# A change to a kernel

A Trainium2 kernel in raw Bass. Each change is traced through the code before it is run; then its result is given, and at the end why.

## The inputs

From the reference program:

~~~python
D_MODEL = 1024
BATCH = 1
SEQ = 1024
DEPTH = 1
DEC_BATCH = 1
DEC_SEQ = 512
PAST_LEN = 128
N_ATT_HEADS = 4
ATT_QK_DIM = 64
ATT_V_DIM = 2 * ATT_QK_DIM
ATT_QK_WIDTH = N_ATT_HEADS * 2 * ATT_QK_DIM
ATT_WIDTH = N_ATT_HEADS * ATT_V_DIM
Q_BLOCK = 128
REL_BUCKETS = 32
REL_MAX_DIST = 128
SSM_D_INNER = D_MODEL
SSM_HEAD_DIM = 64
SSM_HEADS = SSM_D_INNER // SSM_HEAD_DIM
SSM_GROUPS = 2
SSM_HEADS_PER_GROUP = SSM_HEADS // SSM_GROUPS
SSM_STATE = 64
SSM_CONV = 3
SSM_CHUNK = 128
CONV_CH = SSM_D_INNER + 2 * SSM_GROUPS * SSM_STATE
IN_WIDTH = 2 * ATT_QK_WIDTH + ATT_WIDTH + SSM_D_INNER + CONV_CH + 2 * SSM_HEADS
N_EXPERTS = 16
CAPACITY_FACTOR = 2
EXPERT_FF = D_MODEL
PLE_DIM = 256
EPS = 1e-6
kernel_name = 'hybrid_diffattn_ssd_ec_encoder'
~~~

The reference program's inputs, by name, type and shape:

~~~text
x_prompt: float32 [1, 1024, 1024]
x_sample: float32 [1, 512, 1024]
p_prompt: float32 [1, 1, 1024, 256]
p_sample: float32 [1, 1, 512, 256]
rel_bias: float32 [32, 8]
g_mix: float32 [1, 1024]
w_in: float32 [1, 1024, 3872]
conv_w: float32 [1, 3, 1280]
conv_b: float32 [1, 1280]
dt_bias: float32 [1, 2, 16]
a_log: float32 [1, 2, 16]
d_skip: float32 [1, 16]
g_ssm_norm: float32 [1, 1024]
lam_params: float32 [1, 4, 64]
g_subln: float32 [1, 128]
w_att_up: float32 [1, 512, 1024]
w_ssm_up: float32 [1, 1024, 1024]
w_gate: float32 [1, 1024, 2048]
b_gate: float32 [1, 2048]
w_out: float32 [1, 1024, 1024]
g_ffn: float32 [1, 1024]
w_router: float32 [1, 1024, 16]
w_exp_gate: float32 [1, 16, 1024, 1024]
w_exp_up: float32 [1, 16, 1024, 1024]
w_exp_down: float32 [1, 16, 1024, 1024]
w_ple_gate: float32 [1, 1024, 1024]
b_ple_gate: float32 [1, 1024]
w_ple_proj: float32 [1, 256, 1024]
g_final: float32 [1024]
~~~

## The kernel

This version passes the check below. Parts that the changes do not touch are left out, as marked.

~~~python
import math
from contextlib import ExitStack
import concourse.bass as bass
from concourse import mybir
from concourse.alu_op_type import AluOpType as ALU
F32 = mybir.dt.float32
F32R = mybir.dt.float32r
U32 = mybir.dt.uint32
ACT = mybir.ActivationFunctionType
X = mybir.AxisListType.X
P = 128
D = 1024
KT = D // P
T1, T2 = 1024, 512
T = T1 + T2
TT = T // P
TT1 = T1 // P
BLK = 512
NB = T // BLK
HEADS, QK, VD = 4, 64, 128
QKW, VW = HEADS * 2 * QK, HEADS * VD
SH, SP_, SG, SN = 16, 64, 2, 64
XBC = D + 2 * SG * SN
NE, CF = 16, 2
# ... lines 25 to 29 left out
WIN = 256
# ... lines 31 to 33 left out
    def __init__(self, eng, sem, base=0):
        self.eng, self.sem, self.base, self.n = eng, sem, base, 0
# ... lines 36 to 50 left out
    def sem(name):
        used.append(nc.alloc_semaphore(prefix + name))
        return used[-1]
# ... lines 54 to 67 left out
def turn_and_split(nc, rows, gain_row, ident, u_hi, u_lo, w_in, table, one_hot, w_raw, w_hi, w_lo, line):
    W = rows.shape[-1]
    K = W // P
    RING = 4
    WC = w_raw.shape[-1]
# ... lines 73 to 75 left out
        sb = lambda n, s, d=F32: ctx.enter_context(nc.sbuf_tensor("nu_" + n, s, d))
        sem = stage_semaphores(nc, ctx, "nu_")
        gain, idn, eps = sb("gain", [P, W]), sb("idn", [P, P]), sb("eps", [P, 1])
        xt, xn = sb("xt", [P, RING, W]), sb("xn", [P, 2, W])
        ssq, var, root, rstd, fix = (sb(n, [P, 2]) for n in ("ssq", "var", "root", "rstd", "fix"))
# ... lines 81 to 84 left out
        consts_in, set_up, x_in = sem("consts_in"), sem("set_up"), [sem("x_in%d" % r) for r in range(RING)]
# ... lines 86 to 172 left out
def project(nc, u_hi, u_lo, w_in, w_raw, w_hi, w_lo, line, ident, u_hi_d, u_lo_d, qkT_d, v_d, zgT_d, xbcT_d, dt_d, line_d, w_gate, gate_tiles, gw_raw, gw_hi, gw_lo):
    WC, RING = WIN, 6
# ... lines 175 to 193 left out
    with ExitStack() as ctx:
        sb = lambda n, s, d=F32: ctx.enter_context(nc.sbuf_tensor(n, s, d))
        sem = stage_semaphores(nc, ctx, "pj_")
# ... lines 197 to 301 left out
        def _(pe):
            def channels_first(u, s, g):
                pe.wait_ge(w_split, u + 3)
                for j in range(G_CH):
                    m, b = j // NB, j % NB
                    pe.wait_ge(ps_free, g + (j + 1))
                    terms = [(w, v, k) for w, v in ((w_hi, u_hi), (w_lo, u_hi), (w_hi, u_lo)) for k in range(KT)]
# ... lines 309 to 311 left out
            def tokens_first(u, s, g):
                pe.wait_ge(w_split, u + 3)
                for t in range(G_TOK):
                    pe.wait_ge(ps_free, g + (t + 1))
                    terms = [(v, w, k) for v, w in ((u_hi, w_hi), (u_hi, w_lo), (u_lo, w_hi)) for k in range(KT)]
# ... lines 317 to 319 left out
            def steps_of_tokens(u, s, g):
                pe.wait_ge(w_split, u + 3)
                for b in range(NB):
                    pe.wait_ge(ps_free, g + (b + 1))
                    toks = slice(b * BLK, (b + 1) * BLK)
                    terms = [(v, k) for v in (u_hi, u_lo) for k in range(KT)]
# ... lines 326 to 341 left out
def convolve(nc, u_hi, u_lo, w_gate, gate_tiles, w_raw, w_hi, w_lo, xbcT_d, taps_d, ident, xb_d, bcT_d, g_d, dt_d, dt_bias, a_log, tri_d, decay_d, wgt, etot):
# ... lines 343 to 346 left out
    UNITS = [(i, col, blk) for i, col in enumerate(gate_tiles) for blk in range(NB)]
    NG, NTL = len(UNITS), len(gate_tiles)
    LATE = 5
    STEPS = max(XT + LATE, NG)
    NC, H = TT, SH
    SERIES = [1.0 / n for n in (17, 15, 13, 11, 9, 7, 5, 3)]
    PREP = 3 + 5 + len(SERIES) - 1 + 5
    with ExitStack() as ctx:
        sb = lambda n, s, d=F32: ctx.enter_context(nc.sbuf_tensor("cv_" + n, s, d))
        sem = stage_semaphores(nc, ctx, "cv_")
        idn = sb("idn", [P, P])
        raw, mix, gated, nat = sb("raw", [P, 2, T]), sb("mix", [P, 2, T]), sb("gated", [P, 2, T]), sb("nat", [P, 2, TT, P])
        taps = sb("taps", [P, 2, 4])
        gst = sb("gst", [P, 2, BLK])
        tri, ones = sb("tri", [P, 4, P]), sb("ones", [P, P])
        dtb, alog, amp = sb("dtb", [P, 2 * H]), sb("alog", [P, 2 * H]), sb("amp", [P, 2 * H])
        dtr, mag, ex, num, sq, acc, dts, a_, acs, be, rest = (sb(n, [P, NC, 2 * H]) for n in ("dtr", "mag", "ex", "num", "sq", "acc", "dts", "a", "acs", "be", "rest"))
        aT, bTs = sb("aT", [P, 2, 3, P], F32R), sb("bTs", [P, 2, 3, P], F32R)
        ps = ctx.enter_context(nc.psum_tensor("cv_ps", [P, 2, 3 * BLK], F32))
        ps_g = ctx.enter_context(nc.psum_tensor("cv_ps_g", [P, 2, BLK], F32))
        idn_in, landed, step = sem("idn_in"), [sem("landed0"), sem("landed1")], sem("step")
# ... lines 368 to 370 left out
        consts_in, prep, prep_exp, sums_done, be_made = sem("consts_in"), sem("prep"), sem("prep_exp"), sem("sums_done"), sem("be_made")
# ... lines 372 to 494 left out
        def _(pe):
            for n in range(STEPS):
                s = n % 2
                if n < NG:
                    i, _, blk = UNITS[n]
                    toks = slice(blk * BLK, (blk + 1) * BLK)
# ... lines 501 to 504 left out
                    terms = [(w, u, k) for w, u in ((w_hi, u_hi), (w_hi, u_lo), (w_lo, u_hi)) for k in range(KT)]
# ... lines 506 to 544 left out
        def _(sp):
# ... lines 546 to 552 left out
            for n in range(STEPS):
                s = n % 2
                if n < NG:
# ... lines 556 to 559 left out
                    sp.dma_start(g_d[col // KT, col % KT, blk], gst[:, s]).then_inc(g_out[s], 16)
                if n == LATE + 2:
# ... lines 562 to 564 left out
                if 0 <= n - LATE < XT:
                    m = n - LATE
                    sp.wait_ge(copied, m + 1)
                    sp.dma_start(xb_out[:, :, m * P:(m + 1) * P], nat[:, m % 2]).then_inc(nat_out[m % 2], 16)
                    if m == XT - 1:
                        for half in range(2):
                            sp.dma_start(bcT_d[XT - 2 + half], gated[:, half]).then_inc(t_out, 16)
# ... lines 572 to 575 left out
                sp.wait_ge(g_out[s], 16 * (NG // 2))
def attend(nc, qkT_d, v_d, line_d, lam_params, ident, o_d):
    BW = 2 * T1 - P
    UNITS = [(head, g0, b, L) for head in range(HEADS) for g0, L in ((0, T1), (T1, T2)) for b in range(L // P)]
    NU, PER, LATE = len(UNITS), TT, 4
# ... lines 581 to 588 stand in the diff
        idn = sb("idn", [P, P])
        raw = sb("raw", [P, 2, T])
        q_hi, q_lo = sb("q_hi", [P, 2, T], F32R), sb("q_lo", [P, 2, T], F32R)
        k_hi, k_lo = sb("k_hi", [P, 2, T], F32R), sb("k_lo", [P, 2, T], F32R)
        v = sb("v", [P, 2, TT, P])
# ... lines 594 to 597 left out
        o = sb("o", [P, 2, TT, P])
        low, tot = sb("low", [P, 2, 2]), sb("tot", [P, 2, 2])
        inv, ratio = sb("inv", [P, LATE + 2, 2]), sb("ratio", [P, 2])
        lp, lprod, lsum, lexp, ldif, lam = sb("lp", [P, 4, QK]), sb("lprod", [P, 2, QK]), sb("lsum", [P, 2]), sb("lexp", [P, 2]), sb("ldif", [P, 1]), sb("lam", [P, 1])
# ... lines 602 to 610 stand in the diff
        pv_full, o_copied = sem("pv_full"), sem("o_copied")
# ... lines 612 to 660 stand in the diff
                    act.wait_ge(turned, j + 1)
                    if j >= 2:
                        act.wait_ge(pv_full, j - 1)
                    act.activation(aT[:, j % 2, 0:L], ps_t[:, 0:L], ACT.Copy).then_inc(aT_done, 1)
                if k >= LATE:
                    j = k - LATE
                    head, g0, b, L = UNITS[j]
                    act.wait_ge(pv_full, j + 1)
                    if j % PER == 0 and head >= 2:
                        act.wait_ge(o_stored[head % 2], 16 * (head // 2))
                    whole = inv[:, j % (LATE + 2), 0:1]
# ... lines 672 to 691 stand in the diff
                    if k % PER == 0:
                        dve.wait_ge(bias_landed[hs], 32 * (P // REP) * (head // 2 + 1))
                    at = (T1 - P) - b * P
                    if k >= 2:
                        dve.wait_ge(mixed, k - 1)
                    dve.wait_ge(sc_full, k + 1)
                    for m in range(2):
                        dve.tensor_tensor_reduce(S[:, k % 2, m, 0:L], ps_s[:, m, 0:L], bias[:, hs, m, at:at + L], 1.0, 3.0e38, ALU.add, ALU.min, low[:, k % 2, m:m + 1]).then_inc(least, 1)
                if 1 <= k < NU + 1:
# ... lines 701 to 703 left out
                    each = inv[:, j % (LATE + 2)]
                    if j >= LATE + 2:
                        dve.wait_ge(o_copied, j - LATE - 1)
                    dve.reciprocal(each, tot[:, z]).then_inc(inverted, 1)
                    dve.wait_ge(inverted, j + 1)
                    dve.scalar_tensor_tensor(out=ratio[:, z:z + 1], in0=each[:, 1:2], scalar=lam[:], in1=tot[:, z, 0:1], op0=ALU.mult, op1=ALU.mult).then_inc(weighed, 1)
                    if j >= 2:
                        dve.wait_ge(turned, j - 1)
                    dve.wait_ge(weighed, j + 1)
# ... lines 713 to 725 stand in the diff
                        keys = slice(g0 + c * BLK, g0 + (c + 1) * BLK)
                        for i, (q, kk) in enumerate(((q_hi, k_hi), (q_hi, k_lo), (q_lo, k_hi))):
                            for m in range(2):
                                rows = slice(QK * m, QK * (m + 1))
                                last = pe.matmul(ps_s[:, m, c * BLK:(c + 1) * BLK], q[rows, hs, q0:q0 + P], kk[rows, hs, keys], start=i == 0, stop=i == 2)
                    last.then_inc(sc_full, 1)
                if 2 <= k < NU + 2:
# ... lines 733 to 738 stand in the diff
                        last = pe.transpose(ps_t[:, c * P:(c + 1) * P], a[:, j % 2, c * P:(c + 1) * P], idn[:])
                    last.then_inc(turned, 1)
                if k >= 3:
# ... lines 742 to 747 stand in the diff
                        last = pe.matmul(ps_o[:, j % 2, 0:P], aT[:, j % 2, c * P:(c + 1) * P], v[:, head % 2, g0 // P + c], start=c == 0, stop=c == L // P - 1)
                    last.then_inc(pv_full, 1)
def triangles():
# ... lines 751 to 757 stand in the diff
    NG = H * SP_ // SG
    BT, CT = D // P, D // P + 1
    FAR = 1.0e30
    BOTH = 2 * H + 4
    FIRST, LAST = (0, TT1), (TT1 - 1, TT - 1)
    chunk_at = lambda n: NC - 1 - n
    with ExitStack() as ctx:
        sb = lambda n, s, d=F32: ctx.enter_context(nc.sbuf_tensor("sc_" + n, s, d))
        sem = stage_semaphores(nc, ctx, "sc_")
        tri, ones, idn, idr = sb("tri", [P, 4, P]), sb("ones", [P, P]), sb("idn", [P, P]), sb("idr", [P, P], F32R)
        far, pick = sb("far", [P, 2, P], F32R), sb("pick", [P, H])
        dsk = sb("dsk", [P, H])
        x_in = sb("x_in", [P, XR, D + P])
# ... lines 771 to 780 left out
        var = sb("var", [P, NC, P])
        ps = ctx.enter_context(nc.psum_tensor("sc_ps", [P, 8, BLK], F32))
        consts_in, ones_set, far_made, idr_made = sem("consts_in"), sem("ones_set"), sem("far_made"), sem("idr_made")
        picked, laid, bst_in, skip_made, sel_in = sem("picked"), sem("laid"), sem("bst_in"), sem("skip_made"), sem("sel_in")
        x_landed = [sem("x_landed%d" % r) for r in range(XR)]
        spread, st_full, kept, carry_step = sem("spread"), sem("st_full"), sem("kept"), sem("carry_step")
        bc_in, mv_in, z_in = ([sem(n + "0"), sem(n + "1")] for n in ("bc_in", "mv_in", "z_in"))
# ... lines 788 to 794 stand in the diff
        S_STATE, S_EA, S_CB, S_Y = 4, 4, 5, 6
        heads = lambda t: t.rearrange("p (h e) -> p h e", e=SP_)
        flat = lambda t: t.rearrange("p h i -> p (h i)")
        side = lambda d: slice(d * SN, (d + 1) * SN)
        a_hi_d, a_lo_d, b_hi_d, b_lo_d = (decay_d[i] for i in range(4))
        def carry(eng, chain, d, c, to):
            rate = etot[side(d), c, d * H:(d + 1) * H].unsqueeze(2).to_broadcast([SN, H, SP_])
# ... lines 802 to 809 left out
        def _(sp):
            sp.dma_start(x_in[:, 0], xb_d[0][:, 0:D + P]).then_inc(x_landed[0], 16)
            for out, src in ((idn[:], ident), (dsk[:], d_skip.to_broadcast([P, H])), (tri[:], tri_d)):
                sp.dma_start(out, src).then_inc(consts_in, 16)
            for c in range(1, XR):
                sp.dma_start(x_in[:, c], xb_d[c][:, 0:D + P]).then_inc(x_landed[c], 16)
            for a, b in ((0, 2 * H), (BOTH, P)):
                sp.dma_start(sel_raw[a:b], tri_d[0:1, 2].to_broadcast([b - a, P])).then_inc(sel_in, 16)
            for d, (row, side_of) in enumerate(((SN - 1, 1), (SN, 0))):
                at = 2 * H + 2 * d
                sp.dma_start(sel_raw[at:at + 2], tri_d[row:row + 1, side_of].to_broadcast([2, P])).then_inc(sel_in, 16)
            for c in range(XR, NC):
                sp.wait_ge(st_full, c - XR + 1)
                sp.dma_start(x_in[:, c % XR], xb_d[c][:, 0:D + P]).then_inc(x_landed[c % XR], 16)
# ... lines 824 to 829 left out
            for n in range(NC):
                c, s = chunk_at(n), n % 2
                if n >= XR:
                    sp.wait_ge(y_full, 2 * (n - XR) + 2)
                    sp.dma_start(x_in[:, c % XR, 0:D], xb_d[c][:, 0:D]).then_inc(x_landed[c % XR], 16)
                if n >= 2:
                    sp.wait_ge(cb_full, n - 1)
                    sp.wait_ge(scaled, QUADS * (n - 1))
                toks = slice(c * P, (c + 1) * P)
                sp.dma_start(bT[:, s], bcT_d[BT][:, toks].rearrange("(g n) j -> n g j", g=SG)).then_inc(bc_in[s], 16)
                for d in range(2):
                    sp.dma_start(C2[side(d), s], bcT_d[CT][:, toks].rearrange("(g n) i -> n g i", g=SG)).then_inc(bc_in[s], 16)
# ... lines 842 to 848 left out
                if n >= 2:
                    sp.wait_ge(y_read, 2 * (n - 1))
                    before = chunk_at(n - 2)
                    sp.dma_start(yT_d[:, :, before * P:(before + 1) * P], y[:, s]).then_inc(y_out[s], 16)
                sp.dma_start(zg[:, s], zgT_d[:, :, toks]).then_inc(z_in[s], 16)
# ... lines 854 to 863 left out
        def _(dve):
# ... lines 865 to 899 left out
            def scale_c(n, q):
# ... lines 901 to 905 left out
                hs = slice(q * HQ, (q + 1) * HQ)
                dve.tensor_tensor(wide[:, s, hs], ea[:, k % 2], C2[:, s, q // 2].unsqueeze(1).to_broadcast([P, HQ, P]), ALU.mult).then_inc(scaled, 1)
            def decays_times_cb(n, q):
# ... lines 909 to 914 left out
                dve.tensor_tensor(E[:, q], E[:, q], cbs[:, n % 2, q // 2].unsqueeze(1).to_broadcast([P, HQ, P]), ALU.mult).then_inc(m_ready, 1)
            def gate(n, g):
# ... lines 917 to 923 left out
                tiles = slice(g * KT // 2, (g + 1) * KT // 2)
                dve.tensor_tensor(flat(y[:, s, tiles]), ps[:, S_Y + u % 2], flat(zg[:, s, tiles]), ALU.mult).then_inc(y_read, 1)
            def read_squares(n):
                dve.wait_ge(ss_full, n + 1)
                dve.tensor_scalar(var[:, chunk_at(n)], ps[:, S_CB, SG * P:(SG + 1) * P], 1.0 / D, EPS, ALU.mult, ALU.add).then_inc(ss_read, 1)
# ... lines 929 to 946 left out
            read_squares(NC - 2)
            read_squares(NC - 1)
        @block.gpsimd
        def _(pool):
# ... lines 951 to 962 stand in the diff
            act.wait_ge(ones_set, 1)
            act.activation(bst[:].rearrange("p c d j -> p (c d j)"), ones[:, 0:1].to_broadcast([P, NC * 2 * P]), ACT.Copy, scale=0.0).then_inc(zeroed, 1)
            act.activation(mov[:].rearrange("p s i -> p (s i)"), ones[:, 0:1].to_broadcast([P, 2 * H * P]), ACT.Copy, scale=0.0).then_inc(zeroed, 1)
            def lay_rates():
                act.wait_ge(zeroed, 2)
                for d in range(2):
                    at = d * SN + 2 * H
                    act.activation(bst[at:at + 2, :, d], ones[at:at + 2].unsqueeze(1).to_broadcast([2, NC, P]), ACT.Copy)
            def lay_heads(s):
                act.wait_ge(picked, 1)
                for d in range(2):
                    rows = slice(d * SN, d * SN + 2 * H)
                    last = act.activation(mov[rows, s].rearrange("p (h i) -> p h i", i=P), pick[rows].unsqueeze(2).to_broadcast([2 * H, H, P]), ACT.Copy)
                last.then_inc(laid, 1)
            def lay_sides():
                act.wait_ge(consts_in, 48)
                act.activation(idr[:], idn[:], ACT.Copy).then_inc(idr_made, 1)
                act.wait_ge(sel_in, 64)
                act.activation(sel[:], sel_raw[:], ACT.Copy).then_inc(skip_made, 1)
            def scale_skip(h0, h1):
                for h in range(h0, h1):
                    last = act.activation(dskI[:, h], idn[:], ACT.Copy, scale=dsk[:, h:h + 1])
# ... lines 985 to 1001 left out
            def decays(n, q):
# ... lines 1003 to 1012 left out
                if k >= 2:
                    act.wait_ge(scaled, k - 1)
# ... lines 1015 to 1020 left out
            def square(n):
                act.wait_ge(y_read, 2 * n + 2)
                if n >= 2:
                    act.wait_ge(added_up, n - 1)
# ... lines 1025 to 1035 left out
        def _(pe):
# ... lines 1037 to 1057 left out
            def segments(n, q):
# ... lines 1059 to 1065 left out
                for d in range(2):
                    pe.matmul(ps[:, 2 * (k % 2) + d], bst[:, chunk_at(n), d], mov[:, s, cols], start=True, stop=False)
                    pe.matmul(ps[:, 2 * (k % 2) + d], idr[:], far[:, d].unsqueeze(1).to_broadcast([P, HQ, P]), start=False, stop=True).then_inc(seg_full, 1)
# ... lines 1069 to 1071 left out
            def outputs(n, q):
# ... lines 1073 to 1080 left out
                pe.wait_ge(scaled, QUADS * n + q + 1)
# ... lines 1082 to 1091 left out
            def sum_squares(n):
                pe.wait_ge(added_up, n + 1)
# ... lines 1094 to 1106 left out
            for n in range(NC):
                for q in range(QUADS):
# ... lines 1109 to 1112 left out
                        segments(n + 1, q - 2)
                    if q == 0 and n + 1 < NC:
                        c_times_b(n + 1)
                    if q == 2 and n >= 2:
# ... lines 1117 to 1123 stand in the diff
    UNITS = [(i, col, blk) for blk in range(NB) for i, col in enumerate(gate_tiles)]
    NG = len(UNITS)
    w_view = w_gate.rearrange("(k p) c -> p k c", p=P)
    with ExitStack() as ctx:
        sb = lambda n, s, d=F32: ctx.enter_context(nc.sbuf_tensor("no_" + n, s, d))
        sem = stage_semaphores(nc, ctx, "no_")
        gain, idn, eps = sb("gain", [P, VW]), sb("idn", [P, P]), sb("eps", [P, 1])
# ... lines 1131 to 1137 stand in the diff
        ps = ctx.enter_context(nc.psum_tensor("no_ps", [P, 2, K, P], F32))
        ps_g = ctx.enter_context(nc.psum_tensor("no_ps_g", [P, 2, BLK], F32))
        consts_in, set_up, x_in = sem("consts_in"), sem("set_up"), [sem("x_in%d" % r) for r in range(RING)]
        squared, rooted, newton, normed, turned = (sem(n) for n in ("squared", "rooted", "newton", "normed", "turned"))
        hi_done, lo_done, stored = sem("hi_done"), sem("lo_done"), [sem("stored0"), sem("stored1")]
        u_hi_in, u_lo_in = [sem("u_hi_in%d" % b) for b in range(NB)], [sem("u_lo_in%d" % b) for b in range(NB)]
# ... lines 1144 to 1147 left out
        def _(pool):
            pool.dma_start(gain[:].rearrange("p (r c) -> p r c", c=G), gain_row.unsqueeze(1).to_broadcast([P, HEADS, G])).then_inc(consts_in, 16)
            pool.dma_start(idn[:], ident).then_inc(consts_in, 16)
            for n in range(RING):
                pool.dma_start(xt[:, n], o_rows[n]).then_inc(x_in[n], 16)
            for n in range(TT):
                if n + RING < TT:
                    pool.wait_ge(normed, n + 1)
                    pool.dma_start(xt[:, n % RING], o_rows[n + RING]).then_inc(x_in[n % RING], 16)
                pool.wait_ge(lo_done, n + 1)
                for part, out in ((hi, hi_d), (lo, lo_d)):
# ... lines 1159 to 1162 left out
        def _(act):
            def squares(n):
                s, r = n % 2, n % RING
                act.wait_ge(x_in[r], 16 * (n // RING + 1))
# ... lines 1167 to 1172 left out
                act.activation(root[:, s], ssq[:, s], ACT.Sqrt, bias=eps[:, 0:1], scale=1.0 / G).then_inc(rooted, 1)
# ... lines 1174 to 1181 left out
            for n in range(NG):
# ... lines 1183 to 1195 left out
                act.activation(gst[:, s], ps_g[:, s], ACT.Copy).then_inc(g_copied, 1)
        @block.vector
        def _(dve):
# ... lines 1199 to 1212 left out
            def split_lo(t):
                dve.wait_ge(w_hi_done, t + 1)
                dve.tensor_tensor(w_lo[:, t], w_raw[:, t % 2], w_hi[:, t].bitcast(F32), ALU.subtract).then_inc(w_split, 1)
# ... lines 1216 to 1222 left out
            for n in range(TT):
                dve.wait_ge(hi_done, n + 1)
                dve.tensor_tensor(lo[:, n % 2], ps[:, n % 2], hi[:, n % 2].bitcast(F32), ALU.subtract).then_inc(lo_done, 1)
# ... lines 1226 to 1230 left out
        def _(pe):
            def turn(n):
# ... lines 1233 to 1236 left out
                for k in range(K):
                    last = pe.transpose(ps[:, s, k], xn[:, s, k * P:(k + 1) * P], idn[:])
                last.then_inc(turned, 1)
            pe.wait_ge(consts_in, 32)
            for n in range(AHEAD):
# ... lines 1242 to 1259 stand in the diff
        @block.sync
        def _(sp):
            def load_w(t):
                if t >= 2:
                    sp.wait_ge(w_split, t - 1)
                col = gate_tiles[t] * P
# ... lines 1266 to 1274 stand in the diff
                if n + 2 < NTL:
                    load_w(n + 2)
                sp.wait_ge(g_copied, n + 1)
                sp.dma_start(g_d[col // KT, col % KT, blk], gst[:, n % 2]).then_inc(g_out[n % 2], 16)
# ... lines 1279 to 1282 left out
def merge_branches(nc, g_d, o_hi_d, o_lo_d, yT_d, var_d, g_ssm_norm, w_att_up, w_ssm_up, b_gate, m_hi_d, m_lo_d, o_hi, o_lo, y_hi, y_lo, y_raw, w_out):
    KO = VW // P
    KW = KO + KT
    M = D // P
    UNITS = [(blk, tile) for blk in range(NB) for tile in range(M)]
    NU = len(UNITS)
    SLOTS = 4
    TURNS = {2: (0, 1), 3: (2,), 4: (3,), 5: (4,), 6: (5,), 7: (6, 7)}
    with ExitStack() as ctx:
        sb = lambda n, s, d=F32: ctx.enter_context(nc.sbuf_tensor("mg_" + n, s, d))
        sem = stage_semaphores(nc, ctx, "mg_")
        w_raw = sb("w_raw", [P, 2, KW, P])
        w_hi, w_lo = sb("w_hi", [P, 2, KW, P], F32R), sb("w_lo", [P, 2, KW, P], F32R)
        bg = sb("bg", [P, M, 2])
        rstd, gain = sb("rstd", [P, T]), sb("gain", [P, KT])
        var = y_raw[:].rearrange("p k t -> p (k t)")[:, 0:T]
# ... lines 1299 to 1303 left out
        y_landed, consts_in, y_hi_done, y_lo_done = sem("y_landed"), sem("consts_in"), sem("y_hi_done"), sem("y_lo_done")
# ... lines 1305 to 1307 left out
        gated, scaled, multiplied, summed, hi_done, lo_done = (sem(n) for n in ("gated", "scaled", "multiplied", "summed", "hi_done", "lo_done"))
# ... lines 1309 to 1313 left out
        def _(sp):
            for n, (blk, tile) in enumerate(UNITS):
# ... lines 1316 to 1323 left out
                sp.dma_start(g_raw[:, s], g_d[:, tile, blk].rearrange("j p t -> p j t")).then_inc(g_landed[s], 16)
        @block.gpsimd
        def _(pool):
            def load_o(blk):
                toks = slice(blk * BLK, (blk + 1) * BLK)
                for part, src in ((o_hi, o_hi_d), (o_lo, o_lo_d)):
                    pool.dma_start(part[:, :, toks].bitcast(F32), src[:, :, toks]).then_inc(o_landed[blk], 16)
            def load_y(blk):
                pool.dma_start(y_raw[:], yT_d[:, :, blk * BLK:(blk + 1) * BLK]).then_inc(y_landed, 16)
# ... lines 1333 to 1457 left out
        def _(pe):
            for n, (blk, tile) in enumerate(UNITS):
                s = n % 2
                toks = slice(blk * BLK, (blk + 1) * BLK)
# ... lines 1462 to 1466 left out
                terms = [(w, v, k) for w, v in ((w_hi, o_hi), (w_hi, o_lo), (w_lo, o_hi)) for k in range(KO)]
# ... lines 1468 to 1471 left out
                terms = [(w, v, k) for w, v in ((w_hi, y_hi), (w_lo, y_hi), (w_hi, y_lo)) for k in range(KT)]
# ... lines 1473 to 1479 left out
def project_out(nc, m_hi_d, m_lo_d, x, w_out, w_raw, m_slots, w_hi, w_lo, g_ffn, w_router, ident, logits, h_d, u2_d):
    HB = D // BLK
    with ExitStack() as ctx:
        sb = lambda n, s, d=F32: ctx.enter_context(nc.sbuf_tensor("ou_" + n, s, d))
        sem = stage_semaphores(nc, ctx, "ou_")
        idn, gain, wr = sb("idn", [P, P]), sb("gain", [P, D]), sb("wr", [P, KT, NE])
# ... lines 1486 to 1489 left out
        ssq, var, root, rstd, fix = (sb(n, [P, 2]) for n in ("ssq", "var", "root", "rstd", "fix"))
# ... lines 1491 to 1493 left out
        consts_in, w_in, set_up, w_hi_done, w_split = sem("consts_in"), [sem("w_in0"), sem("w_in1")], sem("set_up"), sem("w_hi_done"), sem("w_split")
        m_in, x_in, stored = [sem("m_in0"), sem("m_in1")], [sem("x_in0"), sem("x_in1")], [sem("stored0"), sem("stored1")]
# ... lines 1496 to 1629 left out
def choose_tokens(nc, logits, token_ids, slot_numbers, ident, index, gate, pT, w_ple_proj, ple_d, w_ple_gate, wg_hi, wg_lo0):
# ... lines 1631 to 1634 left out
    KP, HB = PLE // P, D // BLK
    HALVES = [(t, c) for t in range(TT) for c in range(HB)]
    with ExitStack() as ctx:
        sb = lambda n, s, d=F32: ctx.enter_context(nc.sbuf_tensor("ch_" + n, s, d))
        sem = stage_semaphores(nc, ctx, "ch_")
        idn, ids, slots = sb("idn", [P, P]), sb("ids", [P, TT]), sb("slots", [P, P])
# ... lines 1641 to 1648 left out
        w_hi, w_lo = sb("w_hi", [P, KP, D], F32R), sb("w_lo", [P, KP, D], F32R)
# ... lines 1650 to 1655 left out
        consts_in, step, exped, turned, place_turned = (sem(n) for n in ("consts_in", "step", "exped", "turned", "place_turned"))
# ... lines 1657 to 1801 left out
def run_experts(nc, u2_d, index, gate, w_exp_gate, w_exp_up, w_exp_down, ident, h_d):
    WC, RAW, CUT, AHEAD = 256, 4, 4, 3
    Q, MG = D // WC, WC // P
    PAIRS = Q // 2
    UNITS = 3 * Q
# ... lines 1807 to 1809 left out
    with ExitStack() as ctx:
        sb = lambda n, s, d=F32: ctx.enter_context(nc.sbuf_tensor("ex_" + n, s, d))
        sem = stage_semaphores(nc, ctx, "ex_")
        idn = sb("idn", [P, P])
        w_raw = sb("w_raw", [P, RAW, KT, WC])
        w_hi, w_lo = sb("w_hi", [P, CUT // 2, KT, 2, WC], F32R), sb("w_lo", [P, CUT // 2, KT, 2, WC], F32R)
# ... lines 1816 to 1975 left out
        def _(pe):
# ... lines 1977 to 1987 left out
            with pe.Fori(0, NE) as e:
                for j in range(UNITS):
# ... lines 1990 to 1992 left out
                    if j < 2 * Q:
                        pe.wait_ge(w_split, UNITS * e + (j + 1 + RAW))
                        pe.wait_ge(summed, 2 * Q * e + (j + 1))
                        for m in range(MG):
                            cols = slice(m * P, (m + 1) * P)
                            terms = [(w_hi, 2, 0)] + [(w_lo, 1, k) for k in range(KT)] + [(w_hi, 2, k) for k in range(1, KT)]
# ... lines 1999 to 2021 left out
def embed_and_norm(nc, h_d, ple_d, w_hi, w_lo0, w_ple_gate, b_ple_gate, g_final, ident, y_tiles):
    HB = D // BLK
    RING, ROWS = 4, 3
    with ExitStack() as ctx:
        sb = lambda n, s, d=F32: ctx.enter_context(nc.sbuf_tensor("fi_" + n, s, d))
        sem = stage_semaphores(nc, ctx, "fi_")
        idn, bias, gain = sb("idn", [P, P]), sb("bias", [P, D]), sb("gain", [P, D])
# ... lines 2029 to 2033 left out
        var, root, rstd, fix = (sb(n, [P, 2]) for n in ("var", "root", "rstd", "fix"))
        ps_g = ctx.enter_context(nc.psum_tensor("fi_ps_g", [P, 2, HB, BLK], F32))
        ps_t = ctx.enter_context(nc.psum_tensor("fi_ps_t", [P, 2, KT, P], F32))
        idn_in, consts_in, w1_in, w1_split = sem("idn_in"), sem("consts_in"), sem("w1_in"), sem("w1_split")
# ... lines 2038 to 2155 left out
        def _(pe):
# ... lines 2157 to 2163 left out
            def product(n, c):
# ... lines 2165 to 2170 left out
                terms = [(v, w, k) for v, w in ((a_hi, w_hi), (a_lo, w_hi), (a_hi, (w_lo0, w_lo1)[c])) for k in range(KT)]
# ... lines 2172 to 2182 left out
def encoder_layer(nc, x, p, table, g_mix, w_in, taps, dt_bias, a_log, d_skip, g_ssm_norm, lam_params, g_subln, w_att_up, w_ssm_up, w_gate, b_gate, w_out, g_ffn, w_router, w_exp_gate, w_exp_up, w_exp_down, w_ple_gate, b_ple_gate, w_ple_proj, g_final, ident, tri, one_hot, token_ids, slot_numbers, y_prompt, y_sample):
    dram = lambda name, *shape: nc.dram_tensor(name, shape, F32).ap()
    tiles = lambda d: d.rearrange("(i p) c -> i p c", p=P)
    u_hi, u_lo = dram("u_hi_d", P, KT, T), dram("u_lo_d", P, KT, T)
    qkT, v, zgT, xbcT, dt = dram("qkT_d", 2 * QKW, T), dram("v_d", T, VW), dram("zgT_d", P, KT, T), dram("xbcT_d", XBC, T), dram("dt_d", T, 2 * SH)
    xb, bcT = dram("xb_d", T, XBC), dram("bcT_d", XBC // P, P, T)
    line, o = dram("line_d", 2 * HEADS, REP, LINE), dram("o_d", T, VW)
    o_hi, o_lo = dram("o_hi_d", P, VW // P, T), dram("o_lo_d", P, VW // P, T)
    yT, var = dram("yT_d", P, KT, T), dram("var_d", P, T)
    m_hi, m_lo = dram("m_hi_d", P, KT, T), dram("m_lo_d", P, KT, T)
    h, u2 = dram("h_d", T, D), dram("u2_d", T, D)
    decay = dram("decay_d", 4, TT, 2 * SH, P)
    g = dram("g_d", 2, KT, NB, P, BLK)
    ple = dram("ple_d", T, D)
    with nc.sbuf_tensor("wgt", [P, TT, 2 * SH], F32) as wgt, nc.sbuf_tensor("etot", [P, TT, 2 * SH], F32) as etot:
        with nc.sbuf_tensor("u_hi", [P, KT, T], F32R) as u_hi_now, nc.sbuf_tensor("u_lo", [P, KT, T], F32R) as u_lo_now:
            near = [c for c in range(2 * KT) if c % KT < KT // 2]
            with ExitStack() as gate_weights:
                keep = lambda stack, n, s, d=F32: stack.enter_context(nc.sbuf_tensor(n, s, d))
                gw_raw = keep(gate_weights, "gw_raw", [P, 2, KT, P])
                gw_hi, gw_lo = keep(gate_weights, "gw_hi", [P, 2, KT, P], F32R), keep(gate_weights, "gw_lo", [P, 2, KT, P], F32R)
                with ExitStack() as in_weights:
                    w_raw = keep(in_weights, "w_raw", [P, 2, KT, WIN])
                    w_hi, w_lo = keep(in_weights, "w_hi", [P, 2, KT, WIN], F32R), keep(in_weights, "w_lo", [P, 2, KT, WIN], F32R)
                    bias_line = gw_raw[0:2 * HEADS].rearrange("p s k c -> p (s k c)")
                    turn_and_split(nc, x, g_mix, ident, u_hi_now, u_lo_now, w_in, table, one_hot, w_raw, w_hi, w_lo, bias_line)
# ... lines 2209 to 2216 stand in the diff
        with ExitStack() as held:
            keep = lambda n, s, d: held.enter_context(nc.sbuf_tensor(n, s, d))
            turned = keep("o_hi", [P, VW // P, T], F32R), keep("o_lo", [P, VW // P, T], F32R)
            halves = keep("half_hi", [P, 2, KT, BLK], F32R), keep("half_lo", [P, 2, KT, BLK], F32R)
            half_raw = keep("half_raw", [P, KT, BLK], F32)
            merge_branches(nc, g, o_hi, o_lo, yT, var, g_ssm_norm, w_att_up, w_ssm_up, b_gate, m_hi, m_lo, *turned, *halves, half_raw, w_out)
            project_out(nc, m_hi, m_lo, x, w_out, half_raw, turned[1], *halves, g_ffn, w_router, ident, logits, tiles(h), tiles(u2))
        with nc.sbuf_tensor("wg_hi", [P, KT, D], F32R) as wg_hi, nc.sbuf_tensor("wg_lo0", [P, KT, BLK], F32R) as wg_lo0:
            choose_tokens(nc, logits, token_ids, slot_numbers, ident, index, gate, p, w_ple_proj, tiles(ple), w_ple_gate, wg_hi, wg_lo0)
            run_experts(nc, u2, index, gate, w_exp_gate, w_exp_up, w_exp_down, ident, h)
            embed_and_norm(nc, tiles(h), tiles(ple), wg_hi, wg_lo0, w_ple_gate, b_ple_gate, g_final, ident, y_tiles)
def kernel(**inputs):
# ... lines 2229 to 2235 left out
    taps = np.concatenate([layer("conv_w"), layer("conv_b")]).T.reshape(XBC // P, P, 4)
# ... lines 2237 to 2257 left out
~~~

## The check

Each version is built for the chip and then run in the instruction-level simulator with its race detector on. The run must end, and the outputs must be finite and agree with the reference within bounds. A version can fail by a data race, a semaphore race, a deadlock, NaN or inf, wrong values, a read of memory that it has not written, or a refusal by the build. The simulator fills memory that was never written with NaN and refuses most reads of bytes that still belong to an earlier tile.

## Change 1, to the kernel above

~~~diff
--- before.py
+++ after.py
@@ -581,8 +581,7 @@
     STEPS = NU + LATE
     v_in = v_d.rearrange("(i p) c -> p i c", p=P)
     o_out = o_d.rearrange("(i p) c -> p i c", p=P)
-    split_at = {0: 0}
-    split_at.update({PER * (head - 1) + LATE: head for head in range(1, HEADS)})
+    split_at = {PER * (head - 1) + LATE: head for head in range(1, HEADS)}
     with ExitStack() as ctx:
         sb = lambda n, s, d=F32: ctx.enter_context(nc.sbuf_tensor("at_" + n, s, d))
         sem = stage_semaphores(nc, ctx, "at_")
@@ -602,9 +601,9 @@
         ps_s = ctx.enter_context(nc.psum_tensor("at_ps_s", [P, 2, T1], F32))
         ps_t = ctx.enter_context(nc.psum_tensor("at_ps_t", [P, T1], F32))
         ps_o = ctx.enter_context(nc.psum_tensor("at_ps_o", [P, 2, BLK], F32))
-        consts_in, lam_step, lam_exp = sem("consts_in"), sem("lam_step"), sem("lam_exp")
-        landed, bias_landed, o_stored = sem("landed"), [sem("bias0"), sem("bias1")], [sem("o_stored0"), sem("o_stored1")]
-        hi_split, lo_split = sem("hi_split"), sem("lo_split")
+        consts_in, lam_in, lam_step, lam_exp = sem("consts_in"), sem("lam_in"), sem("lam_step"), sem("lam_exp")
+        qk_landed, v_landed, bias_landed, o_stored = sem("qk_landed"), sem("v_landed"), [sem("bias0"), sem("bias1")], [sem("o_stored0"), sem("o_stored1")]
+        hi_split, lo_split, scaled = sem("hi_split"), sem("lo_split"), sem("scaled")
         sc_full, least, exped = sem("sc_full"), sem("least"), sem("exped")
         inverted, weighed, mixed = sem("inverted"), sem("weighed"), sem("mixed")
         turned, aT_done = sem("turned"), sem("aT_done")
@@ -612,49 +611,65 @@
         block = ctx.enter_context(nc.Block())
         @block.sync
         def _(sp):
-            sp.dma_start(idn[:], ident).then_inc(consts_in, 16)
-            sp.dma_start(lp[:], lam_params.to_broadcast([P, 4, QK])).then_inc(consts_in, 16)
             for head in range(HEADS):
                 hs = head % 2
                 if head:
-                    sp.wait_ge(lo_split, head)
-                sp.dma_start(raw[:, 0], qkT_d[head]).then_inc(landed, 16)
-                sp.dma_start(raw[:, 1], qkT_d[HEADS + head]).then_inc(landed, 16)
-                if head >= 2:
-                    sp.wait_ge(pv_full, PER * (head - 1))
-                sp.dma_start(v[:, hs], v_in[:, :, head * VD:(head + 1) * VD]).then_inc(landed, 16)
+                    sp.wait_ge(lo_split, 2 * head)
+                sp.dma_start(raw[:, 0], qkT_d[head]).then_inc(qk_landed, 16)
+                sp.dma_start(raw[:, 1], qkT_d[HEADS + head]).then_inc(qk_landed, 16)
+                if head == 0:
+                    sp.dma_start(lp[:], lam_params.to_broadcast([P, 4, QK])).then_inc(lam_in, 16)
+                    sp.wait_ge(qk_landed, 32)
                 if head >= 2:
                     sp.wait_ge(mixed, PER * (head - 1))
                 for m in range(2):
                     for r in range(0, P, REP):
                         toeplitz = bass.AP(line_d.tensor, (2 * head + m) * REP * LINE + P - 1 - r, [[LINE - 1, REP], [1, BW]])
                         sp.dma_start(bias[r:r + REP, hs, m], toeplitz).then_inc(bias_landed[hs], 16)
+                if head == 0:
+                    sp.dma_start(idn[:], ident).then_inc(consts_in, 16)
+                if head >= 2:
+                    sp.wait_ge(pv_full, PER * (head - 1))
+                sp.dma_start(v[:, hs], v_in[:, :, head * VD:(head + 1) * VD]).then_inc(v_landed, 16)
         @block.gpsimd
         def _(pool):
             for head in range(HEADS):
+                if head + 1 < HEADS:
+                    s = (head + 1) % 2
+                    pool.wait_ge(hi_split, 2 * (head + 1) + 1)
+                    pool.tensor_scalar(raw[:, 0], raw[:, 0], -QK ** -0.5, None, ALU.mult).then_inc(scaled, 1)
+                    pool.wait_ge(scaled, head + 1)
+                    pool.tensor_tensor(q_lo[:, s], raw[:, 0], q_hi[:, s].bitcast(F32), ALU.subtract).then_inc(lo_split, 1)
+                    pool.wait_ge(hi_split, 2 * (head + 1) + 2)
+                    pool.tensor_tensor(k_lo[:, s], raw[:, 1], k_hi[:, s].bitcast(F32), ALU.subtract).then_inc(lo_split, 1)
                 pool.wait_ge(o_copied, PER * (head + 1))
                 pool.dma_start(o_out[:, :, head * P:(head + 1) * P], o[:, head % 2]).then_inc(o_stored[head % 2], 16)
             for done in o_stored:
                 pool.wait_ge(done, 16 * HEADS // 2)
         @block.scalar
         def _(act):
+            def q_split(head):
+                act.wait_ge(qk_landed, 32 * (head + 1))
+                if head >= 2:
+                    act.wait_ge(pv_full, PER * (head - 1))
+                act.activation(q_hi[:, head % 2], raw[:, 0], ACT.Copy, scale=-QK ** -0.5).then_inc(hi_split, 1)
+            def k_split(head):
+                act.activation(k_hi[:, head % 2], raw[:, 1], ACT.Copy).then_inc(hi_split, 1)
             act.preload_act_table(ACT.Exp)
+            q_split(0)
+            k_split(0)
             act.wait_ge(lam_step, 2)
             act.activation(lexp[:], lsum[:], ACT.Exp).then_inc(lam_exp, 1)
             for k in range(STEPS):
-                if k in split_at:
-                    head = split_at[k]
-                    act.wait_ge(landed, 48 * (head + 1))
-                    if head >= 2:
-                        act.wait_ge(pv_full, PER * (head - 1))
-                    hs = head % 2
-                    act.activation(q_hi[:, hs], raw[:, 0], ACT.Copy, scale=-QK ** -0.5)
-                    act.activation(k_hi[:, hs], raw[:, 1], ACT.Copy).then_inc(hi_split, 1)
                 if k < NU:
                     L = UNITS[k][3]
                     for m in range(2):
                         act.wait_ge(least, 2 * k + m + 1)
                         act.activation(S[:, k % 2, m, 0:L], S[:, k % 2, m, 0:L], ACT.Exp, bias=low[:, k % 2, m:m + 1], scale=-1.0, accum_out=tot[:, k % 2, m:m + 1]).then_inc(exped, 1)
+                if k in split_at:
+                    q_split(split_at[k])
+                if k - 1 in split_at:
+                    k_split(split_at[k - 1])
                 if 2 <= k < NU + 2:
                     j = k - 2
                     L = UNITS[j][3]
@@ -672,20 +687,22 @@
                     act.activation(o[:, head % 2, g0 // P + b], ps_o[:, j % 2, 0:P], ACT.Copy, scale=whole).then_inc(o_copied, 1)
         @block.vector
         def _(dve):
-            dve.wait_ge(consts_in, 32)
+            def q_rest(head):
+                dve.wait_ge(hi_split, 2 * head + 1)
+                dve.scalar_tensor_tensor(out=q_lo[:, head % 2], in0=raw[:, 0], scalar=-QK ** -0.5, in1=q_hi[:, head % 2].bitcast(F32), op0=ALU.mult, op1=ALU.subtract).then_inc(lo_split, 1)
+            def k_rest(head):
+                dve.wait_ge(hi_split, 2 * head + 2)
+                dve.tensor_tensor(k_lo[:, head % 2], raw[:, 1], k_hi[:, head % 2].bitcast(F32), ALU.subtract).then_inc(lo_split, 1)
+            dve.wait_ge(lam_in, 16)
             lams = Chain(dve, lam_step)
             lams.step(dve.tensor_tensor(lprod[:], lp[:, 0::2], lp[:, 1::2], ALU.mult))
             lams.step(dve.tensor_reduce(lsum[:], lprod[:], X, ALU.add))
+            q_rest(0)
+            k_rest(0)
             dve.wait_ge(lam_exp, 1)
             lams.step(dve.tensor_tensor(ldif[:], lexp[:, 0:1], lexp[:, 1:2], ALU.subtract))
             lams.step(dve.tensor_scalar(lam[:], ldif[:], -1.0, -LAM_INIT, ALU.mult, ALU.add))
             for k in range(NU + 1):
-                if k in split_at:
-                    head = split_at[k]
-                    hs = head % 2
-                    dve.wait_ge(hi_split, head + 1)
-                    dve.scalar_tensor_tensor(out=q_lo[:, hs], in0=raw[:, 0], scalar=-QK ** -0.5, in1=q_hi[:, hs].bitcast(F32), op0=ALU.mult, op1=ALU.subtract)
-                    dve.tensor_tensor(k_lo[:, hs], raw[:, 1], k_hi[:, hs].bitcast(F32), ALU.subtract).then_inc(lo_split, 1)
                 if k < NU:
                     head, g0, b, L = UNITS[k]
                     hs = head % 2
@@ -713,13 +730,12 @@
                     dve.scalar_tensor_tensor(out=a[:, z, 0:L], in0=S[:, z, 1, 0:L], scalar=ratio[:, z:z + 1], in1=S[:, z, 0, 0:L], op0=ALU.mult, op1=ALU.add).then_inc(mixed, 1)
         @block.tensor
         def _(pe):
-            pe.wait_ge(consts_in, 32)
             for k in range(NU + 3):
                 if k < NU:
                     head, g0, b, L = UNITS[k]
                     hs, q0 = head % 2, g0 + b * P
                     if k % PER == 0:
-                        pe.wait_ge(lo_split, head + 1)
+                        pe.wait_ge(lo_split, 2 * (head + 1))
                     if k:
                         pe.wait_ge(least, 2 * k)
                     for c in range(L // BLK):
@@ -733,6 +749,8 @@
                     j = k - 2
                     L = UNITS[j][3]
                     pe.wait_ge(mixed, j + 1)
+                    if j == 0:
+                        pe.wait_ge(consts_in, 16)
                     if j:
                         pe.wait_ge(aT_done, j)
                     for c in range(L // P):
@@ -742,6 +760,8 @@
                     j = k - 3
                     head, g0, b, L = UNITS[j]
                     pe.wait_ge(aT_done, j + 1)
+                    if j % PER == 0:
+                        pe.wait_ge(v_landed, 16 * (head + 1))
                     if j >= 2:
                         pe.wait_ge(o_copied, j - 1)
                     for c in range(L // P):
@@ -751,7 +771,7 @@
     import numpy as np
     r, c = np.arange(P)[:, None], np.arange(P)[None, :]
     return np.stack([r <= c, r >= c, r > c, r < c], axis=1).astype(np.float32)
-def scan_ssm(nc, xb_d, bcT_d, wgt, etot, zgT_d, d_skip, tri_d, ident, decay_d, yT_d, var_d):
+def scan_ssm(nc, xb_d, bcT_d, wgt, etot, zgT_d, d_skip, tri_d, ident, decay_d, yT_d, var_d, u_hi_d, u_first):
     NC, H, HQ, HG = TT, SH, 4, SH // SG
     QUADS = H // HQ
     XR = 4
@@ -788,7 +808,7 @@
         cb_full, cb_copied, scaled = sem("cb_full"), sem("cb_copied"), sem("scaled")
         seg_full, exped, added, m_ready, y_full = sem("seg_full"), sem("exped"), sem("added"), sem("m_ready"), sem("y_full")
         y_read, y_out, squared, ss_full, ss_read = sem("y_read"), [sem("y_out0"), sem("y_out1")], sem("squared"), sem("ss_full"), sem("ss_read")
-        added_up = sem("added_up")
+        added_up, u_in = sem("added_up"), sem("u_in")
         tree = sem("tree")
         var_out, zeroed = sem("var_out"), sem("zeroed")
         block = ctx.enter_context(nc.Block())
@@ -951,12 +971,15 @@
             t = Chain(pool, tree)
             for n in range(NC):
                 pool.wait_ge(squared, n + 1)
+                if n == 2:
+                    pool.dma_start(u_first[:].bitcast(F32), u_hi_d[:, :, 0:BLK]).then_inc(u_in, 16)
                 t.step(pool.tensor_tensor(y24[:], y2[:, n % 2, 0:4], y2[:, n % 2, 4:8], ALU.add))
                 t.step(pool.tensor_tensor(y22[:], y24[:, 0:2], y24[:, 2:4], ALU.add))
                 if n >= 2:
                     pool.wait_ge(ss_full, n - 1)
                 pool.tensor_tensor(y2s[:, n % 2], y22[:, 0], y22[:, 1], ALU.add).then_inc(added_up, 1)
                 pool.wait_ge(added_up, n + 1)
+            pool.wait_ge(u_in, 16)
         @block.scalar
         def _(act):
             act.preload_act_table(ACT.Exp)
@@ -1117,7 +1140,7 @@
                         sum_squares(n - 2)
             sum_squares(NC - 2)
             sum_squares(NC - 1)
-def turn_attention(nc, o_rows, gain_row, ident, hi_d, lo_d, u_hi_d, u_lo_d, w_gate, gate_tiles, g_d):
+def turn_attention(nc, o_rows, gain_row, ident, hi_d, lo_d, u_first, u_hi_d, u_lo_d, w_gate, gate_tiles, g_d):
     G, RING, AHEAD = VD, 4, 2
     K = VW // P
     NTL = len(gate_tiles)
@@ -1131,7 +1154,8 @@
         xt, xn = sb("xt", [P, RING, VW]), sb("xn", [P, 2, VW])
         ssq, var, root, rstd, fix = (sb(n, [P, 2, HEADS]) for n in ("ssq", "var", "root", "rstd", "fix"))
         hi, lo = sb("hi", [P, 2, K, P], F32R), sb("lo", [P, 2, K, P], F32R)
-        u_hi, u_lo = sb("u_hi", [P, KT, T], F32R), sb("u_lo", [P, KT, T], F32R)
+        u_rest, u_lo = sb("u_rest", [P, KT, T - BLK], F32R), sb("u_lo", [P, KT, T], F32R)
+        of_block = lambda u, k, blk: u_first[:, k] if u is u_rest and blk == 0 else u[:, k, (blk - (u is u_rest)) * BLK:(blk + (u is not u_rest)) * BLK]
         w_raw = sb("w_raw", [P, 2, KT, P])
         w_hi, w_lo = sb("w_hi", [P, NTL, KT, P], F32R), sb("w_lo", [P, NTL, KT, P], F32R)
         gst = sb("gst", [P, 2, BLK])
@@ -1242,18 +1266,18 @@
                 turn(n)
             for n, (i, _, blk) in enumerate(UNITS):
                 s = n % 2
-                toks = slice(blk * BLK, (blk + 1) * BLK)
                 pe.wait_ge(w_hi_done, i + 1)
-                pe.wait_ge(u_hi_in[blk], 16)
+                if blk:
+                    pe.wait_ge(u_hi_in[blk], 16)
                 if n >= 2:
                     pe.wait_ge(g_copied, n - 1)
-                terms = [(w, u, k) for w, u in ((w_hi, u_hi), (w_lo, u_hi), (w_hi, u_lo)) for k in range(KT)]
+                terms = [(w, u, k) for w, u in ((w_hi, u_rest), (w_lo, u_rest), (w_hi, u_lo)) for k in range(KT)]
                 for j, (w, u, k) in enumerate(terms):
                     if j == KT:
                         pe.wait_ge(w_split, i + 1)
                     if j == 2 * KT:
                         pe.wait_ge(u_lo_in[blk], 16)
-                    last = pe.matmul(ps_g[:, s], w[:, i, k], u[:, k, toks], start=j == 0, stop=j == len(terms) - 1)
+                    last = pe.matmul(ps_g[:, s], w[:, i, k], of_block(u, k, blk), start=j == 0, stop=j == len(terms) - 1)
                 last.then_inc(g_full, 1)
                 if n + AHEAD < TT:
                     turn(n + AHEAD)
@@ -1266,9 +1290,11 @@
                 sp.dma_start(w_raw[:, t % 2], w_view[:, :, col:col + P]).then_inc(w_landed[t % 2], 16)
             def load_u(blk):
                 toks = slice(blk * BLK, (blk + 1) * BLK)
-                sp.dma_start(u_hi[:, :, toks].bitcast(F32), u_hi_d[:, :, toks]).then_inc(u_hi_in[blk], 16)
+                if blk:
+                    sp.dma_start(u_rest[:, :, (blk - 1) * BLK:blk * BLK].bitcast(F32), u_hi_d[:, :, toks]).then_inc(u_hi_in[blk], 16)
                 sp.dma_start(u_lo[:, :, toks].bitcast(F32), u_lo_d[:, :, toks]).then_inc(u_lo_in[blk], 16)
             load_w(0)
+            sp.wait_ge(x_in[0], 16)
             load_u(0)
             load_w(1)
             for n, (i, col, blk) in enumerate(UNITS):
@@ -2209,8 +2235,9 @@
                     project(nc, u_hi_now, u_lo_now, w_in, w_raw, w_hi, w_lo, bias_line, ident, u_hi, u_lo, qkT, v, zgT, xbcT, dt, line, w_gate, near, gw_raw, gw_hi, gw_lo)
                 convolve(nc, u_hi_now, u_lo_now, w_gate, near, gw_raw, gw_hi, gw_lo, tiles(xbcT), taps, ident, xb, bcT, g, dt, dt_bias, a_log, tri, decay, wgt, etot)
         attend(nc, tiles(qkT), v, line, lam_params, ident, o)
-        scan_ssm(nc, tiles(xb), bcT, wgt, etot, zgT, d_skip, tri, ident, decay, yT, var)
-    turn_attention(nc, tiles(o), g_subln, ident, o_hi, o_lo, u_hi, u_lo, w_gate, [c for c in range(2 * KT) if c % KT >= KT // 2], g)
+        with nc.sbuf_tensor("u_first", [P, KT, BLK], F32R) as u_first:
+            scan_ssm(nc, tiles(xb), bcT, wgt, etot, zgT, d_skip, tri, ident, decay, yT, var, u_hi, u_first)
+            turn_attention(nc, tiles(o), g_subln, ident, o_hi, o_lo, u_first, u_hi, u_lo, w_gate, [c for c in range(2 * KT) if c % KT >= KT // 2], g)
     tiles_of = lambda d: d.rearrange("b (i p) c -> (b i) p c", p=P)
     y_tiles = [tiles_of(y_prompt)[i] for i in range(TT1)] + [tiles_of(y_sample)[i] for i in range(TT - TT1)]
     with nc.sbuf_tensor("logits", [P, TT, NE], F32) as logits, nc.sbuf_tensor("index", [P, NE + 1, 2], U32) as index, nc.sbuf_tensor("gate", [P, NE + 1, 2], F32) as gate:
~~~

### Trace

1. The diff in order.
- `split_at` loses key 0.
- Semaphores: `landed` becomes `qk_landed` and `v_landed`; `lam_in` and `scaled` are added in `attend`.
- SP: loads are reordered. `raw` waits `lo_split` 2·head, `lp` goes to `lam_in`, `idn` to `consts_in`, and `v` comes last on `v_landed`.
- Pool: it computes `q_lo` and `k_lo` for heads 1 to 3 and scales `raw[:, 0]` in place.
- ACT: `q_split`/`k_split`, two `hi_split` increments per head.
- DVE: `q_rest(0)`/`k_rest(0)` only.
- PE: waits on `lo_split` 2·(head+1), `consts_in` 16 and `v_landed` 16·(head+1).
- `scan_ssm`: a Pool DMA into `u_first` on `u_in`.
- `turn_attention`: `u_rest` plus `of_block`, an SP wait on `x_in[0]`, and no wait for block 0 of u_hi.
- Caller: `u_first` [P, 8, 512] spans both stages.

2. Does the `hi_split` count agree at both ends? Head 0: q gives 1, k gives 2; DVE waits 1 and 2. Head 1: ACT runs `q_split(1)` at k=4 and `k_split(1)` at k=5, giving 3 and 4; Pool with head=0 waits 3 and 4. Head 3: split at k=28 and 29 gives 7 and 8; Pool with head=2 waits 7 and 8. The counts agree.

3. Pool overwrites `raw[:, 0]` in place. Could ACT still be reading it? Pool waits `hi_split` 3, attached to that very activation, and `k_split` reads `raw[:, 1]`. The subtraction waits `scaled` head+1, so the Pool dependency is closed. SP reloads `raw` for head 2 after `lo_split` 4, which follows both subtractions. Both Pool operations use SBUF only, legal for that engine.

4. `lo_split` has two incrementing engines, DVE then Pool. Can Pool's increments meet the wait for 2? Pool needs `hi_split` 3, which needs `qk_landed` 64, which needs SP's head-1 loads, issued after `wait_ge(lo_split, 2)`. DVE's two increments are therefore in before Pool's first. Closed by that chain.

5. Slots of q and k: head 2 overwrites slot 0. `q_split(2)` waits `pv_full` 12, past every head-0 score matmul; `k_split(2)` follows on ACT, and Pool's writes follow `hi_split` 5 and 6. Closed.

6. Is there a cycle? At k=16 ACT needs `pv_full` 12, whose last `aT_done` came from ACT at k=13. Pool with head=1 first waits `o_copied` 12, met by ACT at k=15, then `hi_split` 5 at k=16. PE at k=24 waits `lo_split` 6, supplied by Pool after ACT k=17. SP's `raw` loads for head 2 precede its waits on `mixed` and `pv_full`. No cycle appears.

7. `qk_landed`: head 0's two DMAs reach 32. Head 1's pair is issued after `lo_split` 2, itself after ACT's wait for 32. Each wait covers whole batches. `bias_landed` alternates by parity; head 2's group waits `mixed` 12, after DVE consumed head 0's. `lam_in` and `consts_in` each take one DMA. These close.

8. `v_landed` is a single semaphore for two slots. Head 0 on SP: `sp.dma_start(v[:, hs], ...).then_inc(v_landed, 16)` after the bias and `idn` DMAs. Head 1 on SP: `sp.wait_ge(lo_split, 2)`, two raw loads, bias loads grouped by REP, then the second `v` DMA, also +16 on `v_landed`. The `mixed` and `pv_full` waits stand under `if head >= 2`. Does anything before the head-1 `v` DMA prove that the head-0 `v` DMA landed?

9. `lo_split` 2 comes from `k_rest(0)`, which depends on `hi_split` 2, `qk_landed` 32 and `lam_in` 16. None of these follows `v_landed`. SP itself never waits on `v_landed`. The only waiter is PE, `pe.wait_ge(v_landed, 16 * (head + 1))` at j=0, 12, 24, 36. So both `v` DMAs may be in flight together, each contributing increments of one per SDMA engine. (The number of bias DMAs depends on REP, defined out of print; none of them adds an ordering.)

10. PE at k=3 waits for 16. That value can be made of part of head 0's increments and part of head 1's. The Trainium skill's DMA page says just this: two DMAs in flight sharing one semaphore let the wait pass before the first has landed, and completion is not FIFO per issuing engine. Issue order on SP therefore does not close it. In the old code the same `v` DMA counted in `landed`, and ACT's wait for 48 came before `lo_split` 1 released head 1's loads; the removed block took that ordering away.

11. Could later structure rescue the wait? Head 2's `v` DMA waits `pv_full` 12, after PE's wait for 16 but not after its wait for 32, so `v(1)` and `v(2)` can overlap as well, and the wait for 32 at j=12 is ambiguous too. Elsewhere the kernel gives in-flight slots their own semaphores (`bias_landed`, `o_stored`, `x_in`). The ambiguity stands.

12. The remaining places. `u_first`: Pool issues the DMA at n=2 and waits `u_in` 16 before its block ends; the tensor is live across both stages and `u_hi_d` is filled by `project`. `of_block` gives `u_first[:, k]` for block 0, `u_rest` 0:512 for block 1, 512:1024 for block 2, and `u_lo` 0:512, 512:1024, 1024:1536. Shapes fit. SP's `x_in[0]` 16 is whole before Pool's next DMA there, which waits `normed` 1. Space: `turn_attention` trades 16 KiB for 16 KiB; `scan_ssm` grows by 16 KiB, and its total cannot be formed because allocation lines are left out.

13. `idn` is first read by PE's transpose at j=0, behind `consts_in` 16. `lp` is read behind `lam_in` 16. DVE has no `idn` operand in the printed lines. Closed.

14. Weighing: the ambiguous `v_landed` wait is structural, present whatever the timing, and a detector of semaphore races should report it at the first stage containing it. Stale `v` reads are the same fault seen as data, reached through the semaphore. A space refusal in `scan_ssm` is possible but unsupported. The forecast is a semaphore race on `v_landed`.

Verdict before the run: it fails with a semaphore race (chance of passing: 7 in 100).

### Result

The version failed with a semaphore race.

~~~text
SemaphoreRace: PE (I-5534) waits for semaphore $105 at_v_landed >= 16, which can be met by SP (I-4350) (incremented it to 16) and also by SP (I-4362) (incremented it to 32): on hardware the wait may pass after either.
~~~

## Trying a fix

Steps 8 to 11 found this fault. The message puts `at_v_landed >= 16` on PE, at j = 0, and the increments to 16 and 32 on SP's head-0 and head-1 `v` loads. Each slot needs its own count, so that only that slot's load can meet its wait.

~~~diff
--- before.py
+++ after.py
@@ -603,5 +603,5 @@
         ps_o = ctx.enter_context(nc.psum_tensor("at_ps_o", [P, 2, BLK], F32))
         consts_in, lam_in, lam_step, lam_exp = sem("consts_in"), sem("lam_in"), sem("lam_step"), sem("lam_exp")
-        qk_landed, v_landed, bias_landed, o_stored = sem("qk_landed"), sem("v_landed"), [sem("bias0"), sem("bias1")], [sem("o_stored0"), sem("o_stored1")]
+        qk_landed, v_landed, bias_landed, o_stored = sem("qk_landed"), [sem("v_landed0"), sem("v_landed1")], [sem("bias0"), sem("bias1")], [sem("o_stored0"), sem("o_stored1")]
         hi_split, lo_split, scaled = sem("hi_split"), sem("lo_split"), sem("scaled")
         sc_full, least, exped = sem("sc_full"), sem("least"), sem("exped")
@@ -631,5 +631,5 @@
                 if head >= 2:
                     sp.wait_ge(pv_full, PER * (head - 1))
-                sp.dma_start(v[:, hs], v_in[:, :, head * VD:(head + 1) * VD]).then_inc(v_landed, 16)
+                sp.dma_start(v[:, hs], v_in[:, :, head * VD:(head + 1) * VD]).then_inc(v_landed[hs], 16)
         @block.gpsimd
         def _(pool):
@@ -762,5 +762,5 @@
                     pe.wait_ge(aT_done, j + 1)
                     if j % PER == 0:
-                        pe.wait_ge(v_landed, 16 * (head + 1))
+                        pe.wait_ge(v_landed[head % 2], 16 * (head // 2 + 1))
                     if j >= 2:
                         pe.wait_ge(o_copied, j - 1)
~~~

Heads 0 and 2 count on one semaphore, heads 1 and 3 on the other, and PE waits for 16, 16, 32 and 32. Head 2's load follows `pv_full` 12 and head 3's follows `pv_full` 24, each after PE's earlier wait on that semaphore. The patch adds one semaphore and no SBUF. What remains is a later stage: `u_first` adds 16 KiB to `scan_ssm`, and `wgt` and `etot` now stay live through `turn_attention`; the total of `scan_ssm` cannot be formed. Chance of passing: 89 in 100.

The patched version passed the check.

The run confirms that each of PE's `v_landed` waits now has one load that can complete it, and that both space totals fit the build; a chip was not tried. The patch cures the fault with the two `v` loads still free to overlap, and it gives up no part of the change. All three hunks belong to one split and were run together.

## Why change 1 failed

The Trainium skill's DMA page decides the case: a semaphore shared by two DMAs in flight can reach 16 on a mixture of their engines' increments. Before the change, ACT's wait for `landed` 48 covered `v` as well and came ahead of the `lo_split` that released the next head's loads. On a chip PE may read `v` slot 0 before it has fully landed; that outcome was not run.

The trace in hindsight. The forecast of a semaphore race was right, and steps 8 to 10 decided it.

Step 11's wait for 32 at j=12 recounts correctly: `pv_full` 12 comes at PE's k=14, that wait at k=15. The message does not name it, and the patched version removes that ambiguity as well.

Step 12 is incomplete on the space of `turn_attention`: the call now stands inside the `with` of `wgt` and `etot`, [P, 12, 32] F32 each, so beside the 16 KiB traded for 16 KiB the stage holds 3 KiB per partition more. Step 6 misplaces one wait: Pool's wait for `o_copied` 12 ends its turn with head=0, before the turn with head=1, and the order it argues from stays the same. Neither slip touches the forecast.

In step 12, "`u_hi_d` is filled by `project`" rests on left-out lines, as does the chain up to `normed`. The space doubt in `scan_ssm` is settled: the failing version was built and reached the simulator, and the patched version keeps `u_first` and passed.

To carry over. Where several DMAs count on one semaphore, check for each wait on it that the next DMA is issued either after that wait has passed or after the DMAs which it counts are known to have landed, even when the destinations are different slots. A change that splits a load semaphore can drop the wait that gave this order.
